# A change to a kernel

A Trainium2 kernel in raw Bass. Each change is traced through the code before it is run; then its result is given, and at the end why.

## The inputs

From the reference program:

~~~python
D_MODEL = 1024
BATCH = 1
SEQ = 1024
DEPTH = 2
BLOCK = 128
ROPE_THETA = 500000.0
ROPE_FRACTION = 4
EPS = 1e-6
CONV_CH = 512
CONV_K = 3
DIFF_HEADS = 4
DIFF_DK = 64
DIFF_DV = 128
SWA_Q_HEADS = 16
SWA_KV_HEADS = 4
SWA_HEAD_DIM = 64
SWA_WINDOW = 128
MEM_LEN = 256
XATTN_HEADS = 4
XATTN_HEAD_DIM = 128
N_GROUPS = 4
EXPERTS_PER_GROUP = 8
N_EXPERTS = N_GROUPS * EXPERTS_PER_GROUP
TOP_K = 2
EXPERT_HIDDEN = 512
A_IN = 3 * CONV_CH
DIFF_QK = DIFF_HEADS * 2 * DIFF_DK
B_IN = 2 * DIFF_QK + DIFF_HEADS * DIFF_DV
HYB_IN = A_IN + B_IN
HYB_OUT = CONV_CH + DIFF_HEADS * DIFF_DV
SWA_QW = SWA_Q_HEADS * SWA_HEAD_DIM
SWA_KVW = SWA_KV_HEADS * SWA_HEAD_DIM
SWA_IN = SWA_QW + 2 * SWA_KVW
XATTN_W = XATTN_HEADS * XATTN_HEAD_DIM
kernel_name = "hybrid_conv_diffattn_swa_sink_xmem_hmoe"
_drawn_inputs = setup_inputs
def setup_inputs(seed: int = 0) -> dict:
    key = jax.random.key(seed)
    ks = iter(jax.random.split(key, 32))
    n_even = (DEPTH + 1) // 2
    n_odd = DEPTH // 2
    f32 = jnp.float32
    def nrm(shape, scale):
        return jax.random.normal(next(ks), shape, f32) * scale
    def gain(shape):
        return 1.0 + 0.05 * jax.random.normal(next(ks), shape, f32)
    D = D_MODEL
    return {
        "x": nrm((BATCH, SEQ, D), 1.0),
        "mem": nrm((BATCH, MEM_LEN, D), 1.0),
        "mem_norm": gain((D,)),
        "mem_w_kv": nrm((D, 2 * XATTN_W), D ** -0.5),
        "norm_mix": gain((DEPTH, D)),
        "norm_xattn": gain((DEPTH, D)),
        "norm_ffn": gain((DEPTH, D)),
        "hyb_w_in": nrm((n_even, D, HYB_IN), D ** -0.5),
        "hyb_conv_w": nrm((n_even, CONV_K, CONV_CH), CONV_K ** -0.5),
        "diff_lambda": nrm((n_even, 4, DIFF_DK), 0.1),
        "diff_subln": gain((n_even, DIFF_DV)),
        "hyb_w_out": nrm((n_even, HYB_OUT, D), HYB_OUT ** -0.5),
        "swa_w_qkv": nrm((n_odd, D, SWA_IN), D ** -0.5),
        "swa_b_qkv": nrm((n_odd, SWA_IN), 0.02),
        "swa_sinks": nrm((n_odd, SWA_Q_HEADS), 0.5),
        "swa_w_out": nrm((n_odd, SWA_QW, D), SWA_QW ** -0.5),
        "swa_b_out": nrm((n_odd, D), 0.02),
        "xattn_w_q": nrm((DEPTH, D, XATTN_W), D ** -0.5),
        "xattn_w_o": nrm((DEPTH, XATTN_W, D), XATTN_W ** -0.5),
        "moe_w_group": nrm((DEPTH, D, N_GROUPS), D ** -0.5),
        "moe_b_group": nrm((DEPTH, N_GROUPS), 0.01),
        "moe_w_router": nrm((DEPTH, D, N_EXPERTS), D ** -0.5),
        "moe_b_router": nrm((DEPTH, N_EXPERTS), 0.01),
        "moe_w_gate_up": nrm((DEPTH, N_EXPERTS, D, 2 * EXPERT_HIDDEN), D ** -0.5),
        "moe_w_down": nrm((DEPTH, N_EXPERTS, EXPERT_HIDDEN, D), EXPERT_HIDDEN ** -0.5),
        "final_norm": gain((D,)),
    }
def setup_inputs(seed=0):
    import zlib
    import numpy as np
    out = dict(_drawn_inputs(seed))
    spreads = {}
    factors = {'norm_xattn': 3.13, 'swa_sinks': 5.827, 'moe_b_group': 3.819, 'moe_b_router': 3.401}
    for name, (base, spread) in spreads.items():
        noise = np.random.default_rng([zlib.crc32(name.encode()), seed]).standard_normal(out[name].shape)
        drawn = base * np.exp(spread * noise) if base else spread * noise
        out[name] = __import__('jax').numpy.asarray(drawn.astype(out[name].dtype))
    for name, factor in factors.items():
        out[name] = (out[name] * factor).astype(out[name].dtype)
    return out
~~~

## The kernel

This version passes the check below. Parts that the changes do not touch are left out, as marked.

~~~python
import math
from contextlib import ExitStack
import concourse.bass as bass
from concourse import mybir
P = 128
ALU = mybir.AluOpType
ACT = mybir.ActivationFunctionType
F32 = mybir.dt.float32
BF16 = mybir.dt.bfloat16
U32 = mybir.dt.uint32
I32 = mybir.dt.int32
AX = mybir.AxisListType.X
D = 1024
S = 1024
KD = D // P
NB = S // P
# ... lines 17 to 21 left out
NG, EPG, NE = 4, 8, 32
# ... lines 23 to 45 left out
def build(nc, x, mem, mem_norm, mem_w_kv, norm_mix, norm_xattn, norm_ffn, hyb_w_in, hyb_conv_w,
# ... lines 47 to 50 left out
    with ctx:
        def sb(name, shape, dt=F32):
            return ctx.enter_context(nc.sbuf_tensor(name, shape, dt))
        phase = []
        def sem(name, keep=False):
            s = nc.alloc_semaphore(name=name)
            if not keep:
                phase.append(s)
            return s
        credits = []
        def loop_sem(name, credit):
            s = sem(name)
            credits.append((s, credit))
            return s
# ... lines 65 to 72 left out
        xs = sb("xs", [P, NB, D])
        hT = sb("hT", [P, KD, S])
        yT = sb("yT", [P, KD, S])
        W = sb("W", [P, 14336])
        prob = sb("prob", [P, 2048])
        probT = sb("probT", [P, 1024])
        qk = sb("qk", [P, 3, S])
        raw = sb("raw", [P, S])
        tmp = sb("tmp", [P, S])
        val = sb("val", [P, 1024])
        rope = sb("rope", [P, 2, S])
# ... lines 84 to 118 left out
        pairs = [ctx.enter_context(nc.psum_tensor(f"pair{i}", [P, 1024], F32)) for i in range(3)]
        A, B, C = (t[:, :] for t in pairs)
        pO = ctx.enter_context(nc.psum_tensor("pO", [P, 512], F32))
        pU = ctx.enter_context(nc.psum_tensor("pU", [P, 512], F32))
        h_dram = nc.dram_tensor("h_rows", [S, D], F32, kind="Internal").ap()
        y_dram = nc.dram_tensor("y_rows", [Y_ROWS, D], F32, kind="Internal").ap()
        slot = [W[:, 1024 * b:1024 * (b + 1)].rearrange("p (k n) -> p k n", k=KD) for b in range(6)]
# ... lines 126 to 128 left out
        s_x = [sem(f"x_loaded{c}", keep=True) for c in range(NB)]
        s_rope = sem("rope_loaded", keep=True)
        s_wo = [sem(f"out_weights_loaded{i}", keep=True) for i in range(4)]
# ... lines 132 to 194 left out
        def stream(name, nblk, src, gain, feed, kin=0, w_ready=None, bias=None, dst=hT, rows=False,
# ... lines 196 to 215 left out
            with nc.Block() as block:
                @block.sync
                def _(sp):
# ... lines 219 to 222 left out
                    if bias is not None:
                        sp.dma_start(bbc, bias.partition_broadcast(P)).then_inc(gfin, 16)
# ... lines 225 to 270 left out
                def _(act):
                    for c in range(nblk):
                        if feed == "load":
                            act.wait_ge((s_x if src is xs else s_mem)[c], 16)
# ... lines 275 to 361 left out
                def _(pe):
# ... lines 363 to 372 left out
                    if feed == "project":
                        pe.wait_ge(*w_ready)
                    for c in range(nblk):
                        if feed == "project":
                            if c >= 2:
                                pe.wait_ge(x_done, c - 1)
                            for h in range(2):
                                for k in range(kin):
                                    ins = nc.tensor.matmul((A, B)[c % 2][:, 512 * h:512 * h + 512],
                                                           yT[:, k, c * P:(c + 1) * P],
# ... lines 383 to 387 left out
                        elif not final:
# ... lines 389 to 393 left out
                    if feed == "project" and not final:
                        if rest:
                            pe.wait_ge(ev_done, nblk)
                            rest.logits(pe, 0)
                        transposes(nblk - 1)
                    if rest:
                        pe.wait_ge(ev_done, 2 * nblk)
                        rest.tensor(pe)
                    if window:
# ... lines 403 to 409 stand in the diff
            ADDS = {"M1": ((0, 0, 1), (1, 1, 1)), "M2": ((1, 0, 1), (1, 1, -1)), "M3": ((0, 1, 1), (1, 1, 1)),
                    "M4": ((0, 0, 1), (1, 0, 1)), "M5": ((0, 0, -1), (0, 1, 1)), "M6": ((1, 1, 1),),
                    "M7": ((0, 0, 1),)}
            token_sum = sem(name + "_token_sum")
            weight_sum = sem(name + "_weight_sum")
# ... lines 415 to 426 left out
            spare = val[:, :] if bias is None else rope[:, 0, :]
            qflat = qk[:, :, :].rearrange("p a n -> p (a n)")
# ... lines 429 to 432 left out
            s1, s6, s7 = (pieces(qflat[:, 0:2048]), pieces(qflat[:, 2048:3072], raw[:, :]),
# ... lines 434 to 464 left out
            with nc.Block() as block:
                @block.sync
                def _(sp):
                    if bias is not None:
                        sp.dma_start(bbc, bias.partition_broadcast(P)).then_inc(gfin, 16)
# ... lines 470 to 473 left out
                def _(pool):
                    def token_sums(t):
# ... lines 476 to 484 left out
                        nc.gpsimd.tensor_tensor(a(t, 0, 1), a(t, 0, 1), a(t, 1, 1), ALU.subtract).then_inc(token_sum, 1)
                        nc.gpsimd.tensor_tensor(a(t, 1, 0), a(t, 1, 0), a(t, 0, 0), ALU.subtract).then_inc(token_sum, 1)
                    def inverse_root(c):
                        pool.wait_ge(ms_done, c + 1)
                        nc.gpsimd.tensor_tensor(rstd[:, c:c + 1], msq[:, c:c + 1], mhalf[:, 0:1],
                                                ALU.pow).then_inc(rs_done, 1)
# ... lines 491 to 508 left out
                def _(dve):
# ... lines 510 to 533 left out
                    def add(t, which):
                        dve.wait_ge(multiplied, NPR * t + ORDER.index(which) + 1)
                        ins = None
                        for m, nh, sign in ADDS[which]:
                            c = 2 * t + m
                            xh = xs[:, c, 512 * nh:512 * nh + 512]
                            if (c, nh) in last_add:
                                dve.wait_ge(added, last_add[c, nh])
                            elif bias is not None:
                                dve.wait_ge(biased, c + 1)
                            bank = banks[(NPR * t + ORDER.index(which)) % 6]
                            ins = nc.vector.tensor_tensor(xh, xh, bank, ALU.add if sign > 0 else ALU.subtract)
# ... lines 546 to 548 left out
                    dve.wait_ge(*w_ready)
                    if bias is not None:
                        dve.wait_ge(gfin, 16)
                    for i in range(2):
                        nc.vector.tensor_tensor(s6[i], wb(0, 0)[:, 2 * i:2 * i + 2, :], wb(0, 1)[:, 2 * i:2 * i + 2, :],
                                                ALU.add).then_inc(weight_sum, 1)
                    dve.wait_ge(weight_sum, 2)
                    nc.vector.tensor_tensor(wb(0, 1), wb(0, 1), wb(1, 1), ALU.subtract).then_inc(weight_sum, 1)
                    for i in range(2):
                        nc.vector.tensor_tensor(s7[i], wb(1, 0)[:, 2 * i:2 * i + 2, :], wb(1, 1)[:, 2 * i:2 * i + 2, :],
                                                ALU.add).then_inc(weight_sum, 1)
                    dve.wait_ge(weight_sum, 5)
# ... lines 561 to 566 stand in the diff
                            mean_square(2 * t - 2)
                        add(t, "M2")
                        if t:
                            normed(2 * t - 2)
# ... lines 571 to 588 left out
                def _(pe):
# ... lines 590 to 599 left out
                    def product(t, which):
# ... lines 601 to 603 left out
                        if t == 0 and which in W_SUMS:
                            pe.wait_ge(weight_sum, W_SUMS[which])
# ... lines 606 to 612 left out
                    pe.wait_ge(*w_ready)
# ... lines 614 to 630 left out
        def memory_kv(pe, block):
# ... lines 632 to 634 left out
            if 0 <= c < XH:
                for k in range(KD):
                    ins = nc.tensor.matmul((A, B)[c // 2][:, 512 * (c % 2):512 * (c % 2) + MEM],
# ... lines 638 to 640 left out
            elif XH <= c < XH + MB:
                m = c - XH
                for k in range(KD):
                    ins = nc.tensor.matmul((pO, pU)[m][:, :], memT[:, k, m * P:(m + 1) * P],
                                           w_out[:, k, 512:1024], start=(k == 0), stop=(k == KD - 1))
                ins.then_inc(mkv_done, 1)
        def keep_memory_kv(act):
            for h in range(XH):
                act.wait_ge(mkv_done, h + 1)
                nc.scalar.activation(memK[:, h, :], (A, B)[h // 2][:, 512 * (h % 2):512 * (h % 2) + MEM], ACT.Copy)
            for m in range(MB):
                act.wait_ge(mkv_done, XH + m + 1)
                nc.scalar.activation(memV[:, m, :], (pO, pU)[m][:, :], ACT.Copy)
        W_Q, W_K, W_V, W_C, W_U, W_B = range(6)
        hyb_col = (1536, 2048, 2560, CONV_CH, 2 * CONV_CH, 0)
        hyb_w_loaded = [sem(f"hyb_w{b}_loaded", keep=True) for b in range(6)]
        def load_first_hybrid(sp):
            for b in range(6):
                sp.dma_start(slot[b], hyb_w_in[0].rearrange("(k p) n -> p k n", p=P)[:, :, hyb_col[b]:hyb_col[b] + P]
                             ).then_inc(hyb_w_loaded[b], 16)
# ... lines 661 to 668 stand in the diff
            c_copied = loop_sem("hyb_c_copied", 4)
            cu_done = loop_sem("hyb_cu_done", 4)
            tapped = loop_sem("hyb_conv_tap", 12)
            gated = loop_sem("hyb_gated", 4)
            scored = loop_sem("hyb_scores", 16)
# ... lines 674 to 681 left out
            weighed = loop_sem("hyb_pv", 8)
            o_copied = loop_sem("hyb_o_copied", 8)
            sub_step = loop_sem("hyb_subln_step", 4)
            sub_rstd = loop_sem("hyb_subln_rstd", 1)
            o_turned = loop_sem("hyb_oT_psum", 2)
            o_stored = loop_sem("hyb_oT_copied", 2)
            passed = sem("hyb_passed")
            CH = 256
            conv = raw[:, :]
            gu = w_out[:, KD - 1, :]
            partner = [i + 8 if i < 8 else i - 8 if i < 16 else i for i in range(32)]
# ... lines 693 to 698 stand in the diff
                return FIRST + 1 + sum(BEHIND[:n])
            with nc.Block() as block:
                @block.sync
                def _(sp):
                    give_credits(sp)
                    with sp.Fori(1, 4) as j:
# ... lines 705 to 729 stand in the diff
                        pe.wait_ge(w_loaded[b], j * 16)
                        pe.wait_ge((gated, c_copied, cu_done)[kind], j * 4 + q + (1 if kind else 0))
                        for k in range(KD):
                            ins = nc.tensor.matmul(pU[:, 0:CH], slot[b][:, k, :], hT[:, k, q * CH:(q + 1) * CH],
                                                   start=(k == 0), stop=(k == KD - 1))
                        ins.then_inc(chunk, 1)
                    def scores(j, n):
                        w = (n + 1) * P
                        pe.wait_ge(exped, j * 16 + 2 * n)
                        for f in range(0, w, 512):
                            f1 = min(w, f + 512)
                            for m in range(2):
                                half = slice(64 * m, 64 * m + 64)
                                nc.tensor.matmul((A, B)[m][:, f:f1], qk[half, 0, n * P:(n + 1) * P],
                                                 qk[half, 1, f:f1], start=True, stop=f1 != w)
                        for m in range(2):
                            nc.tensor.matmul((A, B)[m][:, w - P:w], ident_b[:], mask_b[:, 1, :],
                                             start=False, stop=True).then_inc(scored, 1)
# ... lines 748 to 758 left out
                    def weigh(j, n):
                        pe.wait_ge(copied0, j * 8 + n + 1)
                        pe.wait_ge(o_copied, j * 8 + n)
                        for b in range(n + 1):
                            if b == 4:
                                pe.wait_ge(copied1, j * 4 + n - 3)
                            ins = nc.tensor.matmul(pO[:, 0:P], probT[:, b * P:(b + 1) * P], vv[:, b, :],
                                                   start=(b == 0), stop=(b == n))
                        ins.then_inc(weighed, 1)
                    def turn_out(j):
# ... lines 769 to 771 left out
                        pe.sem_inc(passed, 1)
                        for b in range(NB):
                            ins = nc.tensor.transpose(C[:, b * P:(b + 1) * P], ofull[:, b, :], ident[:])
                            if b % 4 == 3:
# ... lines 776 to 796 stand in the diff
                            turn(j, n)
                            if n + 1 < NB:
                                scores(j, n + 1)
                            weigh(j, n)
# ... lines 801 to 804 left out
                def _(act):
                    def c_chunk(j, i):
                        if i % 3 == 0:
                            q = i // 3
                            act.wait_ge(chunk, j * 12 + i + 1)
                            act.wait_ge(rope_step, j * 8 + 6)
                            nc.scalar.activation(conv[:, q * CH:(q + 1) * CH], pU[:, 0:CH],
                                                 ACT.Copy).then_inc(c_copied, 1)
                    def exps(j, n):
                        w = (n + 1) * P
                        for m in range(2):
# ... lines 816 to 818 left out
                                act.wait_ge(combined, j * 8 + n)
                                if n > 4:
                                    act.wait_ge(turned1, j * 4 + n - 4)
                            nc.scalar.activation(prob[:, 1024 * m:1024 * m + w], (A, B)[m][:, 0:w],
# ... lines 823 to 840 stand in the diff
                        act.wait_ge(sub_step, j * 4)
                        act.wait_ge(turned1, j * 4)
                        exps(j, 0)
                        c_chunk(j, FIRST)
                        for n in range(NB):
                            act.wait_ge(turned0, j * 8 + n + 1)
                            act.wait_ge(weighed, j * 8 + n)
                            w0 = min((n + 1) * P, 512)
                            nc.scalar.activation(probT[:, 0:w0], C[:, 0:w0], ACT.Copy).then_inc(copied0, 1)
# ... lines 850 to 852 left out
                                c_chunk(j, chunk_at(n) + i)
                    for h in range(2):
                        act.wait_ge(o_turned, 5 * 2 + h + 1)
                        nc.scalar.activation(yT[:, 7, 512 * h:512 * h + 512], C[:, 512 * h:512 * h + 512],
# ... lines 857 to 865 stand in the diff
                        q, kind = i // 3, i % 3
                        c0, c1 = q * CH, (q + 1) * CH
                        if kind == 1:
                            dve.wait_ge(chunk, j * 12 + i + 1)
                            dve.wait_ge(c_copied, j * 4 + q + 1)
                            dve.wait_ge(gated, j * 4 + q)
                            nc.vector.tensor_tensor(gu[:, c0:c1], conv[:, c0:c1], pU[:, 0:CH],
# ... lines 873 to 883 left out
                        if kind == 2:
                            dve.wait_ge(chunk, j * 12 + i + 1)
                            dve.wait_ge(tapped, j * 12 + 3 * q + 3)
                            nc.vector.tensor_tensor(
                                yT[:, bass.ds(j - 1, 1), c0:c1].rearrange("p a n -> p (a n)"),
                                conv[:, c0:c1], pU[:, 0:CH], ALU.mult).then_inc(gated, 1)
                    def maxima(j, n):
                        for m in range(2):
                            dve.wait_ge(scored, j * 16 + 2 * n + m + 1)
                            dve.wait_ge(exped, j * 16 + 2 * n + m - 1)
                            nc.vector.tensor_reduce(nmax[:, 0, m:m + 1], (A, B)[m][:, 0:(n + 1) * P], AX, ALU.max,
                                                    negate=True).then_inc(maxed, 1)
                    def combine(j, n):
                        w = (n + 1) * P
                        dve.wait_ge(exped, j * 16 + 2 * n + 2)
                        dve.wait_ge(o_copied, j * 8 + n)
                        nc.vector.reciprocal(rsum[:, 0, 0:2], psum_[:, 0, 0:2]).then_inc(ratio_step, 1)
                        dve.wait_ge(ratio_step, j * 16 + 2 * n + 1)
                        nc.vector.tensor_scalar(ratio[:, 0:1], psum_[:, 0, 0:1], rsum[:, 0, 1:2],
                                                neg_lam[:, 0:1], ALU.mult, ALU.mult).then_inc(ratio_step, 1)
# ... lines 904 to 923 stand in the diff
                        maxima(j, 0)
                        combine(j, 0)
                        ub_chunk(j, FIRST)
                        for n in range(NB):
                            w = (n + 1) * P
                            if n > 3:
                                dve.wait_ge(turned1, j * 4 + n - 3)
                                dve.wait_ge(weighed, j * 8 + n)
                                nc.vector.tensor_copy(probT[:, 512:w], C[:, 512:w]).then_inc(copied1, 1)
                            if n + 1 < NB:
                                maxima(j, n + 1)
                            dve.wait_ge(weighed, j * 8 + n + 1)
                            nc.vector.tensor_scalar(ofull[:, n, :], pO[:, 0:P], rsum[:, 0, 0:1], None,
                                                    ALU.mult).then_inc(o_copied, 1)
# ... lines 938 to 941 left out
                        dve.wait_ge(o_copied, j * 8 + 8)
# ... lines 943 to 955 left out
        NBLK, K_, V_ = 6, 4, 5
        win_w_loaded = [sem(f"win_w{b}_loaded", keep=True) for b in range(NBLK)]
        def load_window(sp, j, b):
            w_src = swa_w_qkv[0].rearrange("(k p) n -> p k n", p=P)
            if b in (K_, V_):
                c0 = (j - 1) * P + 1024 + 256 * (b - K_)
                sp.dma_start(slot[b % 3], w_src[:, :, c0:c0 + P]).then_inc(win_w_loaded[b], 16)
# ... lines 963 to 970 left out
        def window_attention():
            NS = 2 * NB
            w_loaded = win_w_loaded
            product = [loop_sem(f"win_product{b}", 1) for b in range(NBLK)]
            vb_loaded = sem("win_v_bias_loaded")
            k_doubled = sem("win_k_in_both_halves")
            raw_done = loop_sem("win_raw", 5)
            rope_step = loop_sem("win_rope_step", 20)
            v_added = loop_sem("win_v_added", 1)
            scored = loop_sem("win_scores", NS)
# ... lines 981 to 988 left out
            turned = loop_sem("win_probT_psum", NS)
            copied = loop_sem("win_probT_copied", NS)
            weighed = loop_sem("win_pv", NS)
            o_stored = loop_sem("win_oT_stored", NS)
            passed = sem("win_passed")
# ... lines 994 to 1004 left out
            partner = [i + 8 if i < 8 else i - 8 if i < 16 else i for i in range(32)]
            def width(s):
                return P if s < 2 else 256
            def at(j, s):
# ... lines 1009 to 1011 left out
            def project_block(pe, c):
                for b in range(3):
                    if c == 0:
                        pe.wait_ge(w_loaded[b], 32)
# ... lines 1016 to 1018 left out
                    if c == NB - 1:
                        ins.then_inc(product[b], 1)
            def on_sync(sp):
                def double_keys(j):
                    sp.wait_ge(rope_step, j * 20 + 20)
                    sp.dma_start(Kd[0][64:128, :], Kd[0][0:64, :]).then_inc(k_doubled, 16)
                    sp.dma_start(Kd[1][0:64, :], Kd[1][64:128, :]).then_inc(k_doubled, 16)
                for j, b in [(j, b) for j in (1, 2) for b in range(NBLK)][3:]:
                    if (j, b) == (2, 2):
                        double_keys(1)
                    sp.wait_ge(product[(b + 3) % 6], j + 1 if b >= 3 else j)
                    load_window(sp, j, b)
                    if b == V_:
                        sp.wait_ge(turned, j * NS)
# ... lines 1033 to 1036 left out
            def on_tensor(pe):
                def project(j, b):
                    pe.wait_ge(w_loaded[b], j * (16 if b == K_ else 32))
                    if b == 2:
                        pe.wait_ge(o_stored, j * NS)
                    if b >= 3:
                        pe.wait_ge(raw_done, j * 5 + b - 2)
                    for n in range(2):
                        for k in range(KD):
                            ins = nc.tensor.matmul(place[b][n], slot[b % 3][:, k, :], hT[:, k, 512 * n:512 * n + 512],
                                                   start=(k == 0), stop=(k == KD - 1))
                    ins.then_inc(product[b], 1)
                def scores(j, s):
# ... lines 1050 to 1052 left out
                    pe.wait_ge(exped, at(j, s - 2))
# ... lines 1054 to 1062 left out
                    ins.then_inc(scored, 1)
                def turn(j, s):
                    pe.wait_ge(normed, at(j, s))
                    pe.wait_ge(copied, at(j, s - 1))
# ... lines 1067 to 1070 left out
                    ins.then_inc(turned, 1)
                def weigh(j, s):
                    n, g, nb = s // 2, s % 2, width(s) // P
                    pe.wait_ge(copied, at(j, s))
                    pe.wait_ge(o_stored, at(j, s - 2))
# ... lines 1076 to 1081 left out
                    ins.then_inc(weighed, 1)
                for j in (1, 2):
# ... lines 1084 to 1087 left out
                    pe.wait_ge(w_loaded[V_], j * 16)
                    pe.wait_ge(raw_done, j * 5 + 3)
# ... lines 1090 to 1094 left out
                    ins.then_inc(product[V_], 1)
                    pe.wait_ge(rope_step, j * 20 + 20)
# ... lines 1097 to 1107 left out
            def on_scalar(act):
                def exps(j, s):
# ... lines 1110 to 1113 left out
                    for r in range(4):
                        ins = nc.scalar.activation(PR[s % 3][:, r, 0:w], SC[i][:, r, 0:w], ACT.Exp,
                                                   bias=nmax[:, i, r:r + 1], accum_out=psum_[:, i, r:r + 1])
# ... lines 1117 to 1125 left out
                for j in (1, 2):
                    act.wait_ge(turned, j * NS)
                    for t in range(5):
                        act.wait_ge(product[t], j + 1)
                        act.wait_ge(rope_step, j * 20 + 4 * t - 2)
                        bias = k_bias[:, bass.ds(j - 1, 1)] if t == K_ else win_bias[:, bass.ds(4 * (j - 1) + t, 1)]
                        for n in range(2):
                            ins = nc.scalar.activation(raw[:, 512 * n:512 * n + 512], place[t][n], ACT.Identity,
                                                       bias=bias, scale=1.0 if t == K_ else 0.125)
# ... lines 1135 to 1218 left out
        def load_cross(sp, l):
            w_q = xattn_w_q[l].rearrange("(k p) n -> p k n", p=P)
            for h in range(XH):
                sp.dma_start(slot[h], w_q[:, :, h * P:(h + 1) * P]).then_inc(cross_w_loaded[l], 16)
# ... lines 1223 to 1226 left out
        def cross_attention(l):
# ... lines 1228 to 1230 left out
            scored = sem(name + "_scores")
# ... lines 1232 to 1238 left out
            weighed = sem(name + "_pv")
            scaled = sem(name + "_o_scaled")
            o_turned = sem(name + "_oT_psum")
            o_stored = sem(name + "_oT_stored")
# ... lines 1243 to 1332 left out
            def on_scalar(act):
# ... lines 1334 to 1337 left out
                def exps(s):
# ... lines 1339 to 1341 left out
                    for r in range(4):
                        ins = nc.scalar.activation(PR[s % 2][:, r, :], SC[s % 2][:, r, :], ACT.Exp,
                                                   bias=nmax[:, s % 2, r:r + 1],
# ... lines 1345 to 1403 left out
        class Routing:
# ... lines 1405 to 1525 left out
            def rooms(self):
                at = [4]
# ... lines 1528 to 1542 left out
            def vector(self, dve):
# ... lines 1544 to 1561 left out
                spare, full, lfrom, pick, hop = room(NE), room(NE), room(NE), room(NE), room(NE)
# ... lines 1563 to 1715 left out
        def experts(l, behind=None):
# ... lines 1717 to 1732 left out
            passed = sem(n_ + "_passed")
# ... lines 1734 to 1741 left out
            gain = gains[:, 3 + 3 * l, :]
            def rounds(eng):
                return eng.value_load(nround[0:1, 0:1], min_val=R_MIN, max_val=R_MAX)
            with nc.Block() as block:
# ... lines 1746 to 1798 left out
                def _(pe):
# ... lines 1800 to 1842 left out
                    def hidden_half(i):
                        pe.wait_ge(hid_s, i)
                        pe.wait_ge(hl_ready, i)
                        pe.sem_inc(passed, 1)
# ... lines 1847 to 1895 left out
                def _(act):
                    def silu_wide(i):
                        act.wait_ge(gul_used, i * 4)
                        nc.scalar.activation(gate_l, A[:, 0:512], ACT.Silu).then_inc(silu_l, 1)
                    def silu_half(i):
                        act.wait_ge(gus_used, i * 4)
                        nc.scalar.activation(gate_s, pO[HS:2 * HS, :], ACT.Silu).then_inc(silu_s, 1)
                    def keep_hidden_wide(i):
                        act.wait_ge(hl_turned, i)
                        nc.scalar.activation(ht_l.rearrange("p f n -> p (f n)"), pU[:, :], ACT.Copy).then_inc(hl_ready, 1)
                    def store_wide(i):
                        act.wait_ge(dnl_used, i * 2)
                        act.wait_ge(yl_stored, i * 16)
                        nc.scalar.activation(y_l[:, 0:512], B[:, 0:512], ACT.Copy).then_inc(yl0, 1)
# ... lines 1910 to 1912 left out
                    def store_half(i):
                        act.wait_ge(dns_used, i * 2 + 4)
                        act.wait_ge(ys_stored, i * 32)
                        nc.scalar.activation(y_s, pO[:, :], ACT.Copy).then_inc(ys_copied, 1)
# ... lines 1917 to 1933 left out
                    act.sem_inc(passed, 1)
                    act.wait_ge(ys_stored, n * 32 + 32)
                    act.sem_inc(passed, 1)
                @block.vector
                def _(dve):
# ... lines 1939 to 1950 left out
                    def hide_wide(i):
                        dve.wait_ge(silu_l, i)
                        nc.vector.tensor_tensor(hidden_l, gate_l, A[:, 512:1024], ALU.mult).then_inc(hid_l, 1)
                    def hide_half(i):
                        dve.wait_ge(silu_s, i)
                        nc.vector.tensor_tensor(hidden_s, gate_s, pO[0:HS, :], ALU.mult).then_inc(hid_s, 1)
                    def keep_hidden_half(i):
                        dve.wait_ge(hs_turned, i)
                        nc.vector.tensor_copy(ht_s.rearrange("p f n -> p (f n)"), pU[:, 0:256]).then_inc(hs_ready, 1)
                    def keep_y(i):
                        dve.wait_ge(dnl_used, i * 2)
                        dve.wait_ge(yl_stored, i * 16)
                        nc.vector.tensor_copy(y_l[:, 512:1024], B[:, 512:1024]).then_inc(yl1, 1)
# ... lines 1964 to 1967 left out
                    with dve.Fori(1, n) as i:
# ... lines 1969 to 1977 left out
        def load_out_matrix(w, i):
            def go(sp):
                k = w.shape[0] // P
                sp.dma_start(w_out[:, 0:k, :], w.rearrange("(k p) n -> p k n", p=P)).then_inc(s_wo[i], 16)
# ... lines 1982 to 1984 left out
        stream("memory", MB, memx, 0, "load", dst=memT)
        end_phase()
        def during_first_norm(sp):
            load_first_hybrid(sp)
            sp.dma_start(rope[:, :, :], rope_tables).then_inc(s_rope, 16)
        stream("in0", NB, xs, 1, "load", preload=during_first_norm, pe_side=memory_kv, act_tail=keep_memory_kv)
# ... lines 1991 to 1997 stand in the diff
                strassen_stream("mix1", 5, (s_wo[2], 16), cross_attention(1), bias=swa_b_out[0], preload=lambda sp: load_cross(sp, 1))
                end_phase()
            route = routing(l)
            stream(f"att{l}", NB, xs, 3 + 3 * l, "project", kin=4, w_ready=(s_wo[1 + 2 * l], 16), rows=True,
                   preload=route.load_early, rest=route)
# ... lines 2003 to 2005 left out
            if l == 0:
                stream("moe0_in", NB, xs, 4, "combine", window=window_attention())
            else:
                stream("moe1_in", NB, xs, 6, "combine", final=True)
# ... lines 2010 to 2014 left out
def shape_constants():
# ... lines 2016 to 2020 left out
    rope = np.zeros((P, 2, S), f)
# ... lines 2022 to 2068 left out
~~~

## The check

Each version is built for the chip and then run in the instruction-level simulator with its race detector on. The run must end, and the outputs must be finite and agree with the reference within bounds. A version can fail by a data race, a semaphore race, a deadlock, NaN or inf, wrong values, a read of memory that it has not written, or a refusal by the build. The simulator fills memory that was never written with NaN and refuses most reads of bytes that still belong to an earlier tile.

## Change 1, to the kernel above

~~~diff
--- before.py
+++ after.py
@@ -403,7 +403,7 @@
                         pe.wait_ge(ev_done, 2 * nblk)
                         project_block(pe, nblk - 1)
                         window_tensor(pe)
-        def strassen_stream(name, gain, w_ready, rest, bias=None, preload=None):
+        def strassen_stream(name, gain, w_ready, rest, bias=None, preload=None, x_ready=None):
             NT, KH = NB // 2, KD // 2
             ORDER = ("M2", "M5", "M3", "M4", "M1", "M7", "M6")
             NPR = len(ORDER)
@@ -561,6 +561,9 @@
                     nc.vector.tensor_tensor(wb(1, 0), wb(1, 0), wb(0, 0), ALU.subtract).then_inc(weight_sum, 1)
                     nc.vector.tensor_tensor(s1[0], wb(0, 0), wb(1, 1), ALU.add).then_inc(weight_sum, 1)
                     for t in range(NT):
+                        if x_ready:
+                            for c in (2 * t, 2 * t + 1):
+                                dve.wait_ge(x_ready[c], 32)
                         if bias is not None:
                             add_bias(t)
                         if t:
@@ -661,8 +664,10 @@
         def hybrid():
             w_in = hyb_w_in[0].rearrange("(k p) n -> p k n", p=P)
             w_loaded = hyb_w_loaded
-            product = [loop_sem(f"hyb_product{b}", 1) for b in range(3)]
-            raw_done = loop_sem("hyb_raw", 2)
+            qk_product = loop_sem("hyb_qk_product", 7)
+            v_product = loop_sem("hyb_v_product", 1)
+            row_sum, weight_sum = sem("hyb_row_sum"), loop_sem("hyb_weight_sum", 4)
+            q_kept, qk_sum = loop_sem("hyb_first_kept", 1), loop_sem("hyb_qk_sum", 7)
             rope_step = loop_sem("hyb_rope_step", 8)
             v_copied = loop_sem("hyb_v_copied", 1)
             chunk = loop_sem("hyb_conv_chunk", 12)
@@ -693,6 +698,14 @@
             ofull = tmp[:, :].rearrange("p (n e) -> p n e", n=NB)
             osq = prob[:, 0:1024].rearrange("p (n e) -> p n e", n=NB)
             vv = val[:, :].rearrange("p (n e) -> p n e", n=NB)
+            raw_k = probT[:, :]
+            h11, h12 = hT[:, 0:4, 0:512], hT[:, 0:4, 512:1024]
+            h21, h22 = hT[:, 4:8, 0:512], hT[:, 4:8, 512:1024]
+            T1, T2, T3, T4 = (xs[:, 2 * i:2 * i + 2, :].rearrange("p a (b n) -> p (a b) n", n=512) for i in range(4))
+            w11, w12 = slot[W_Q][:, 0:4, :], slot[W_Q][:, 4:8, :]
+            w21, w22 = slot[W_K][:, 0:4, :], slot[W_K][:, 4:8, :]
+            spare = yT[:, 6:8, :].rearrange("p a n -> p (a n)")
+            S1, S2, S3, S4 = (spare[:, 512 * i:512 * i + 512].rearrange("p (k n) -> p k n", n=P) for i in range(4))
             FIRST, BEHIND = 2, (1, 1, 1, 1, 1, 1, 1, 2)
             assert FIRST + 1 + sum(BEHIND) == 12
             def chunk_at(n):
@@ -705,25 +718,46 @@
                         for b in range(6):
                             if b in (W_C, W_U, W_B):
                                 sp.wait_ge({W_C: c_copied, W_U: cu_done, W_B: gated}[b], j * 4 + 4)
+                            elif b == W_V:
+                                sp.wait_ge(v_product, j + 1)
                             else:
-                                sp.wait_ge(product[b], j + 1)
+                                sp.wait_ge(qk_product, j * 7 + 7)
                             sp.sem_inc(passed, 1)
                             sp.dma_start(slot[b], w_in[:, :, bass.ds(j * P + hyb_col[b], P)]
                                          ).then_inc(w_loaded[b], 16)
                     wo = hyb_w_out[0].rearrange("(k p) n -> p k n", p=P)
                     sp.dma_start(w_out[:, 0:KD - 1, :], wo[:, 0:KD - 1, :]).then_inc(s_wo[0], 16)
+                    sp.wait_ge(qk_product, 7 * 5)
+                    for c in range(NB):
+                        sp.dma_start(xs[:, c, :], x[0, c * P:(c + 1) * P, :]).then_inc(s_x[c], 16)
                     sp.wait_ge(gated, 4 * 5)
                     sp.dma_start(w_out[:, KD - 1, :], wo[:, KD - 1, :]).then_inc(s_wo[0], 16)
                 @block.tensor
                 def _(pe):
-                    def project(j, b, pair):
-                        pe.wait_ge(w_loaded[b], j * 16)
-                        for n in range(2):
-                            for k in range(KD):
-                                ins = nc.tensor.matmul(pair[:, 512 * n:512 * n + 512], slot[b][:, k, :],
-                                                       hT[:, k, 512 * n:512 * n + 512],
-                                                       start=(k == 0), stop=(k == KD - 1))
-                        ins.then_inc(product[b], 1)
+                    def queries_and_keys(j):
+                        def times(bank, w, h):
+                            for k in range(4):
+                                ins = nc.tensor.matmul(bank, w[:, k, :], h[:, k, :], start=(k == 0), stop=(k == 3))
+                            ins.then_inc(qk_product, 1)
+                        pe.wait_ge(w_loaded[W_Q], j * 16)
+                        pe.wait_ge(w_loaded[W_K], j * 16)
+                        times(A[:, 0:512], w11, h11)
+                        pe.wait_ge(weight_sum, j * 4 + 1)
+                        pe.wait_ge(row_sum, 1)
+                        times(B[:, 0:512], S3, T3)
+                        pe.wait_ge(weight_sum, j * 4 + 3)
+                        pe.wait_ge(row_sum, 2)
+                        times(A[:, 512:1024], S2, T2)
+                        pe.wait_ge(row_sum, 3)
+                        times(B[:, 512:1024], S1, T1)
+                        pe.wait_ge(gated, j * 4)
+                        times(pU[:, :], w12, h21)
+                        pe.wait_ge(o_copied, j * 8)
+                        pe.wait_ge(row_sum, 4)
+                        times(pO[:, :], w22, T4)
+                        pe.wait_ge(weight_sum, j * 4 + 4)
+                        pe.wait_ge(qk_sum, j * 7 + 2)
+                        times(B[:, 0:512], S4, h22)
                     def project_chunk(j, i):
                         q, kind = i // 3, i % 3
                         b = (W_C, W_U, W_B)[kind]
@@ -776,21 +810,21 @@
                                 ins.then_inc(o_turned, 1)
                     with pe.Fori(1, 5) as j:
                         pe.wait_ge(exped, j * 16)
-                        project(j, W_Q, A)
+                        queries_and_keys(j)
                         turn_out(j)
-                        project(j, W_K, B)
-                        pe.wait_ge(o_stored, j * 2 + 2)
-                        pe.wait_ge(raw_done, j * 2 + 1)
+                        pe.wait_ge(q_kept, j + 1)
+                        pe.wait_ge(qk_sum, j * 7 + 6)
                         pe.wait_ge(w_loaded[W_V], j * 16)
                         for n in range(NB):
                             for k in range(KD):
                                 ins = nc.tensor.matmul(A[:, n * P:(n + 1) * P], hT[:, k, n * P:(n + 1) * P],
                                                        slot[W_V][:, k, :], start=(k == 0), stop=(k == KD - 1))
-                        ins.then_inc(product[W_V], 1)
+                        ins.then_inc(v_product, 1)
                         for i in range(FIRST):
                             project_chunk(j, i)
                         pe.wait_ge(rope_step, j * 8 + 8)
                         pe.wait_ge(v_copied, j + 1)
+                        pe.wait_ge(o_stored, j * 2 + 2)
                         scores(j, 0)
                         project_chunk(j, FIRST)
                         for n in range(NB):
@@ -823,18 +857,15 @@
                                                  ACT.Exp, bias=nmax[:, 0, m:m + 1],
                                                  accum_out=psum_[:, 0, m:m + 1]).then_inc(exped, 1)
                     with act.Fori(1, 5) as j:
-                        act.wait_ge(product[W_Q], j + 1)
+                        act.wait_ge(qk_product, j * 7 + 1)
                         act.wait_ge(gated, j * 4)
-                        nc.scalar.activation(raw[:, :], A, ACT.Copy, scale=0.125).then_inc(raw_done, 1)
+                        nc.scalar.activation(raw[:, 0:512], A[:, 0:512], ACT.Copy).then_inc(q_kept, 1)
                         for h in range(2):
                             act.wait_ge(o_turned, j * 2 + h + 1)
                             nc.scalar.activation(
                                 yT[:, bass.ds(j + 2, 1), 512 * h:512 * h + 512].rearrange("p a n -> p (a n)"),
                                 C[:, 512 * h:512 * h + 512], ACT.Copy, scale=subln[:, 0:1]).then_inc(o_stored, 1)
-                        act.wait_ge(product[W_K], j + 1)
-                        act.wait_ge(rope_step, j * 8 + 2)
-                        nc.scalar.activation(raw[:, :], B, ACT.Copy).then_inc(raw_done, 1)
-                        act.wait_ge(product[W_V], j + 1)
+                        act.wait_ge(v_product, j + 1)
                         nc.scalar.activation(val[:, :], A, ACT.Copy).then_inc(v_copied, 1)
                         for i in range(FIRST):
                             c_chunk(j, i)
@@ -857,9 +888,24 @@
                                              ACT.Copy, scale=subln[:, 0:1]).then_inc(o_stored, 1)
                 @block.gpsimd
                 def _(pool):
-                    with pool.Fori(1, 5) as j:
+                    def weight_sums(j):
+                        pool.wait_ge(w_loaded[W_Q], j * 16)
+                        pool.wait_ge(w_loaded[W_K], j * 16)
+                        pool.wait_ge(qk_product, j * 7)
+                        nc.gpsimd.tensor_tensor(S3, w11, w21, ALU.subtract).then_inc(weight_sum, 1)
+                        nc.gpsimd.tensor_tensor(S1, w21, w22, ALU.add).then_inc(weight_sum, 1)
+                        pool.wait_ge(weight_sum, j * 4 + 2)
+                        nc.gpsimd.tensor_tensor(S2, S1, w11, ALU.subtract).then_inc(weight_sum, 1)
+                        pool.wait_ge(weight_sum, j * 4 + 3)
+                        nc.gpsimd.tensor_tensor(S4, w12, S2, ALU.subtract).then_inc(weight_sum, 1)
+                    def inverse_root(j):
                         pool.wait_ge(sub_step, j * 4 + 3)
                         nc.gpsimd.tensor_tensor(rstd[:, :], msq[:, :], mhalf[:, :], ALU.pow).then_inc(sub_rstd, 1)
+                    weight_sums(1)
+                    with pool.Fori(1, 4) as j:
+                        weight_sums(j + 1)
+                        inverse_root(j)
+                    inverse_root(4)
                 @block.vector
                 def _(dve):
                     def ub_chunk(j, i):
@@ -904,20 +950,56 @@
                         dve.wait_ge(ratio_step, j * 16 + 2 * n + 2)
                         nc.vector.scalar_tensor_tensor(prob[:, 0:w], prob[:, 1024:1024 + w], ratio[:, 0:1],
                                                        prob[:, 0:w], ALU.mult, ALU.add).then_inc(combined, 1)
+                    nc.vector.tensor_tensor(T3, h22, h12, ALU.subtract).then_inc(row_sum, 1)
+                    dve.wait_ge(row_sum, 1)
+                    nc.vector.tensor_tensor(T2, T3, h11, ALU.add).then_inc(row_sum, 1)
+                    nc.vector.tensor_tensor(T1, h12, h11, ALU.subtract).then_inc(row_sum, 1)
+                    dve.wait_ge(row_sum, 3)
+                    nc.vector.tensor_tensor(T4, T2, h21, ALU.subtract).then_inc(row_sum, 1)
+                    def sum_products(j):
+                        dve.wait_ge(qk_product, j * 7 + 3)
+                        dve.wait_ge(q_kept, j + 1)
+                        nc.vector.tensor_tensor(raw[:, 512:1024], raw[:, 0:512], A[:, 512:1024],
+                                                ALU.add).then_inc(qk_sum, 1)
+                        dve.wait_ge(qk_sum, j * 7 + 1)
+                        dve.wait_ge(weighed, j * 8)
+                        nc.vector.tensor_tensor(raw_k[:, 0:512], raw[:, 512:1024], B[:, 0:512],
+                                                ALU.add).then_inc(qk_sum, 1)
+                        dve.wait_ge(qk_sum, j * 7 + 2)
+                        dve.wait_ge(qk_product, j * 7 + 4)
+                        nc.vector.tensor_tensor(raw_k[:, 512:1024], raw_k[:, 0:512], B[:, 512:1024],
+                                                ALU.add).then_inc(qk_sum, 1)
+                        nc.vector.tensor_tensor(raw[:, 512:1024], raw[:, 512:1024], B[:, 512:1024],
+                                                ALU.add).then_inc(qk_sum, 1)
+                        dve.wait_ge(qk_product, j * 7 + 5)
+                        nc.vector.tensor_tensor(raw[:, 0:512], raw[:, 0:512], pU[:, :], ALU.add).then_inc(qk_sum, 1)
+                        dve.wait_ge(qk_sum, j * 7 + 3)
+                        dve.wait_ge(qk_product, j * 7 + 6)
+                        nc.vector.tensor_tensor(raw_k[:, 0:512], raw_k[:, 0:512], pO[:, :],
+                                                ALU.subtract).then_inc(qk_sum, 1)
+                    def turn_pairs(j, t, src, dst, turned, scale):
+                        at = j * 8 + 4 * t
+                        dve.sem_inc(passed, 1)
+                        nc.vector.stream_shuffle(turned, src, partner).then_inc(rope_step, 1)
+                        dve.wait_ge(scored, j * 16)
+                        nc.vector.scalar_tensor_tensor(dst, src, scale, rope[:, 0, :], ALU.mult,
+                                                       ALU.mult).then_inc(rope_step, 1)
+                        dve.wait_ge(rope_step, at + 1)
+                        nc.vector.scalar_tensor_tensor(turned, turned, scale, rope[:, 1, :], ALU.mult,
+                                                       ALU.mult).then_inc(rope_step, 1)
+                        dve.wait_ge(rope_step, at + 3)
+                        nc.vector.tensor_tensor(dst, dst, turned, ALU.add).then_inc(rope_step, 1)
                     dve.wait_ge(s_rope, 16)
                     with dve.Fori(1, 5) as j:
-                        for t, turned in ((0, tmp[:, :]), (1, qk[:, 2, :])):
-                            at = j * 8 + 4 * t
-                            dve.wait_ge(raw_done, j * 2 + t + 1)
-                            dve.wait_ge(o_turned, j * 2 + 2)
-                            dve.sem_inc(passed, 1)
-                            nc.vector.stream_shuffle(turned, raw[:, :], partner).then_inc(rope_step, 1)
-                            dve.wait_ge(scored, j * 16)
-                            nc.vector.tensor_tensor(qk[:, t, :], raw[:, :], rope[:, 0, :], ALU.mult).then_inc(rope_step, 1)
-                            dve.wait_ge(rope_step, at + 1)
-                            nc.vector.tensor_tensor(turned, turned, rope[:, 1, :], ALU.mult).then_inc(rope_step, 1)
-                            dve.wait_ge(rope_step, at + 3)
-                            nc.vector.tensor_tensor(qk[:, t, :], qk[:, t, :], turned, ALU.add).then_inc(rope_step, 1)
+                        sum_products(j)
+                        dve.wait_ge(qk_sum, j * 7 + 6)
+                        turn_pairs(j, 0, raw_k, qk[:, 1, :], qk[:, 2, :], 1.0)
+                        dve.wait_ge(qk_product, j * 7 + 7)
+                        nc.vector.tensor_tensor(raw[:, 512:1024], raw[:, 512:1024], B[:, 0:512],
+                                                ALU.add).then_inc(qk_sum, 1)
+                        dve.wait_ge(qk_sum, j * 7 + 7)
+                        dve.wait_ge(o_turned, j * 2 + 2)
+                        turn_pairs(j, 1, raw[:, :], qk[:, 0, :], tmp[:, :], 0.125)
                         for i in range(FIRST):
                             ub_chunk(j, i)
                         dve.wait_ge(rope_step, j * 8 + 8)
@@ -1991,7 +2073,7 @@
         end_phase()
         hybrid()
         end_phase()
-        strassen_stream("mix0", 2, (s_wo[0], 32), cross_attention(0), preload=lambda sp: load_cross(sp, 0))
+        strassen_stream("mix0", 2, (s_wo[0], 32), cross_attention(0), preload=lambda sp: load_cross(sp, 0), x_ready=s_x)
         end_phase()
         for l in range(2):
             if l == 1:
~~~

### Trace

1. The hunks, in order.
 - `strassen_stream` gains `x_ready`; the DVE waits `x_ready[c] >= 32` for c = 2t, 2t+1 before the adds.
 - `hybrid` replaces `product[0..2]` and `raw_done` with `qk_product` (credit 7), `v_product` (1), `row_sum` (0), `weight_sum` (4), `q_kept` (1) and `qk_sum` (7).
 - New views: `raw_k` on `probT`, T1..T4 on `xs`, S1..S4 on `yT[:, 6:8]`, and quarters of `hT` and of slots W_Q and W_K.
 - SP: new reload waits; `x` is loaded into `xs` again.
 - PE: seven half-depth products into A, B, pU and pO; the `o_stored` wait moves to just before `scores(j, 0)`.
 - ACT: keeps only A's first bank; two raw copies go.
 - Pool: weight sums. DVE: row sums, product sums, `turn_pairs`.
 - `mix0` passes `x_ready=s_x`.

2. Is the algebra right? S3 = w11-w21, S1 = w21+w22, S2 = S1-w11, S4 = w12-S2; T3 = h22-h12, T2 = T3+h11, T1 = h12-h11, T4 = T2-h21. Products in order: P1 = w11·h11, P7 = S3·T3, P6 = S2·T2, P5 = S1·T1, P2 = w12·h21, P4 = w22·T4, P3 = S4·h22.
 The DVE forms raw[512:] = P1+P6, raw_k[0:512] = that+P7, raw_k[512:] = that+P5, raw[512:] += P5, raw[0:512] = P1+P2, raw_k[0:512] -= P4, raw[512:] += P3. This is Winograd's form: raw holds queries and raw_k holds keys. For instance key left = P1+P6+P7-P4. Expanding, S2·T2 + w11·h11 + S3·T3 leaves w21·h11 + w22·h21 after P4. Signs agree.
 The 0.125 once on the ACT copy is now `scale` for t=1, on both the cosine and the partner term. It is applied once to each.

3. Shapes. T_i is xs[:, 2i:2i+2, :] split into [P, 4, 512], equal to h11. S_i is 512 elements as [P, 4, 128], equal to w11. Four S fill 2048 = yT rows 6 and 7. Each matmul writes 512 fp32, one bank. Each DVE sum has one PSUM input. Pool touches only SBUF. All inputs start at partition 0, so the quadrant hazard has no subject.

4. Does ACT's store to `yT[:, j + 2]` destroy S? j=1,2,3 write rows 3, 4, 5; j=4 writes row 6, where S1 and S2 lie; the tail writes row 7. ACT waits `o_turned` j*2+h+1, raised by transposes issued after all seven products of j=4. The Trainium skill on TensorE says matmuls complete in program order. P3 waited `weight_sum` 20, so Pool's reads of S1 and S2 are over too. Pool's loop is 1..3 and calls `weight_sums(j + 1)`, so nothing writes S after j=4. Row 3's early store is replaced by `gated` at j=4.

5. Weight sums by hand. j=1: Pool waits `qk_product` 7 (credit) and both weights at 16, then S3 and S1, wait 6, S2, wait 7, S4. PE takes S3 at 5, S2 and S1 at 7, S4 at 8. Could a credit arriving late let a wait pass on the wrong increments? Pool can add only 2 before its wait for 6, so PE's 5 needs the credit of 4 and S3. Middle, j=2: Pool waits 32 on both weights, loaded after `qk_product` 14, and rewrites S only after 14. Last, j=4: waits 64 and 28. SP's reload after j*7+7 follows P3, hence follows all four Pool sums that read the slots.
 The Pool page warns about producers without a wait; S1→S2 and S2→S4 both have one.

6. PSUM, bank by bank.
 - A0, A1, B0 and B1 are written after `exped` j*16, so the last exps have read A and B, and the maxima came before those.
 - pU: `gated` j*4 covers chunk 11, kind 2, the last reader. pO: `o_copied` j*8.
 - P3 overwrites B0 after `qk_sum` j*7+2, the sum that read P7. The DVE may then read B1, another bank.
 - V overwrites both banks of A after `q_kept` j+1 and `qk_sum` j*7+6, which also covers pU and pO for the chunks and `weigh`.
 - `scores` overwrites B after `rope_step` j*8+8, later than the P3 sum.
 - C: turned outputs are read by ACT until `o_stored` j*2+2, now awaited before scores and thus before `turn(j, 0)`. V and chunks do not use C.

7. SBUF reuse. `raw[:, 0:512]`: ACT waits `gated` j*4, after the conv reads. The DVE's first write of raw[512:] waits `q_kept`, so it follows too. Chunk copies into conv wait `rope_step` j*8+6; queries are t=1 now, so steps 5 and 6 are exactly its two reads of raw. `probT` is written as `raw_k` after `weighed` j*8; ACT's next probT copy waits `turned0`, which comes after `rope_step` j*8+8. Would losing the `o_turned` wait hurt the key turn? It goes to qk[:, 2], not to tmp; the query turn into tmp still has `o_turned` j*2+2. qk[:, 0:2] is rewritten after `scored` j*16.

8. DVE read-after-write chain: sum 2 waits 1, sum 3 waits 2, sums 5 and 6 have 1 and 3, the shuffle waits 6, sum 7 is followed by wait 7. Sum 4 rewrites raw[512:] whose reader, sum 2, has been awaited. In the row sums, T2 waits 1 and T4 waits 3.

9. Cycle search at j=1: PE issues the first six products, then needs `qk_sum` 9; that needs `qk_product` 10 and `q_kept` 2, whose ACT wait is `qk_product` 8. All are available. P3, `turn_out`, ACT stores, then V at `qk_sum` 13, which needs `qk_product` 13. Pool at j=1 waits 14 before `inverse_root(1)`; PE reaches 14 without any root. Iterations 2 to 4 repeat. The tail `inverse_root(4)` gives four roots, as before.

10. `xs`: the T tensors overwrite the old x, which is needed there only until the previous phase ended. SP waits 35 = 7·5, the last product, then loads rows into all eight blocks; `s_x` goes 16 to 32. `s_x` is kept across phases, and the DVE waits both blocks before `add_bias` and `add(t, ...)`, which touch only c = 2t+m. Any other reader of xs in mix0 stands in left-out lines; the normed and mean-square calls printed follow the adds.

11. Forecast: no fault follows from the printed lines. The riskiest new access is S1/S2 in yT row 6 against ACT's store at j=4, closed by `act.wait_ge(o_turned, j * 2 + h + 1)` behind the products. What remains is left-out code that may use xs or yT, and slightly larger rounding ahead of the routing.

Verdict before the run: it passes the check (chance of passing: 86 in 100).

### Result

The version passed the check.

## Why change 1 passed

A near version failed with a data race:

~~~text
PsumBankConflict: PSUM bank conflict (core 0): PE WRITE(pU) and the earlier DVE READ(pU) both use PSUM bank 7, partitions 0-31, and nothing orders them: the earlier instruction is DVE instruction #67 and engine PE is only synchronized with DVE instructions through #64.
Prior Instruction I-1390 : DVE TensorTensor wait:S[hyb_qk_product]>=R[DVE_tmp_1387] out=[dt.float32@raw_set:[[1024, 128], [1, 512]]] in=[dt.float32@raw_set:[[1024, 128], [1, 512]], dt.float32@pU_set:[[512, 128], [1, 512]]] op=AluOpType.add  update:S[hyb_qk_sum]++1
[cut]
~~~

From that version to this one:

~~~diff
--- before.py
+++ after.py
@@ -814,5 +814,5 @@
                         turn_out(j)
                         pe.wait_ge(q_kept, j + 1)
-                        pe.wait_ge(qk_sum, j * 7 + 1)
+                        pe.wait_ge(qk_sum, j * 7 + 6)
                         pe.wait_ge(w_loaded[W_V], j * 16)
                         for n in range(NB):
~~~

The near version broke at the reuse of `pU`. The fifth product, `times(pU[:, :], w12, h21)`, is read by the DVE's fifth sum, `raw[:, 0:512], raw[:, 0:512], pU[:, :]`. PE writes `pU` next in `project_chunk(j, 0)`, whose printed waits are `w_loaded` and `gated` at j*4. Neither covers that read.

The line that does is `pe.wait_ge(qk_sum, j * 7 + 6)`, ahead of V and, through PE's order, ahead of the chunks. At j=1 it asks for 13: a credit of 7 plus six sums. The seventh sum cannot fill in, because the DVE itself waits for `j * 7 + 6` before it.

The near version asked for `j * 7 + 1`, while PE had already waited for `j * 7 + 2` before the S4 product. The message names a DVE add with `pU` as input and PE synchronised through DVE #64 only, the read being #67. That gap of three fits sums two and five. `A` stayed covered there by `q_kept` and the first sum.

The rule comes from the message and the code: a PE write to a bank needs order after the DVE's read of it. The Trainium skill's PSUM page agrees and says the chip does not arbitrate such a collision but raises an error. The near version on a chip: not run.

The trace in hindsight. The forecast was right. Step 6 decided it: the wait for `qk_sum` j*7+6 "also covers pU and pO for the chunks", which for `pU` is exactly the protection the near version lacked. The trace ranked S1/S2 in yT row 6 as riskiest instead; that access is sound, but the near run shows `pU` as a place where one number breaks the kernel. Step 10 and the doubt in step 11 rested on left-out readers of `xs` and `yT`; the pass settles those for the simulator, and the rounding doubt for the tested inputs.

To carry over. When one accumulated product is split into several that DVE sums drain from different PSUM banks, check that what PE has waited for before reusing each bank covers the sum that reads that bank (its own count, or a later DVE count such as `rope_step`), including banks first reused several instructions after the wait.
